# A change to a kernel

A Trainium2 kernel in raw Bass. Each change is traced through the code before it is run; then its result is given, and at the end why.

## The inputs

From the reference program:

~~~python
D_MODEL = 1024
BATCH = 1
SEQ = 1024
DEPTH = 2
MIX_WIDTH = D_MODEL
A_WIDTH = MIX_WIDTH // 2
B_WIDTH = MIX_WIDTH - A_WIDTH
A_HEADS = 8
A_HEAD_DIM = A_WIDTH // A_HEADS
B_HEADS = 8
CHUNK = 128
CONV_WIDTH = 3
IN_COLS = 2 * A_WIDTH + 3 * B_WIDTH
POOL_WINDOWS = (2, 4, 8, 16)
POOL_GROUPS = len(POOL_WINDOWS)
POOL_GROUP_DIM = D_MODEL // POOL_GROUPS
N_GROUPS = 4
EXPERTS_PER_GROUP = 8
N_EXPERTS = N_GROUPS * EXPERTS_PER_GROUP
TOP_K = 2
D_EXPERT = D_MODEL // 2
DISPATCH_BLOCK = 128
EPS = 1e-6
N_EVEN = (DEPTH + 1) // 2
N_ODD = DEPTH // 2
kernel_name = "hybrid_sgu_conv_pool_hmoe_adaln"
_drawn_inputs = setup_inputs
def setup_inputs(seed: int = 0) -> dict:
    key = jax.random.key(seed)
    ks = jax.random.split(key, 24)
    D = D_MODEL
    def nrm(k, shape, scale):
        return jax.random.normal(k, shape, jnp.float32) * scale
    gate_offset = jnp.concatenate([jnp.zeros((2 * D,), jnp.float32), jnp.ones((D,), jnp.float32),
                                   jnp.zeros((2 * D,), jnp.float32), jnp.ones((D,), jnp.float32)])
    return {
        "x": nrm(ks[0], (BATCH, SEQ, D), 1.0),
        "c": nrm(ks[1], (BATCH, D), 1.0),
        "w_ada": nrm(ks[2], (DEPTH, D, 6 * D), 0.25 * D ** -0.5),
        "b_ada": nrm(ks[3], (DEPTH, 6 * D), 0.02) + gate_offset,
        "norm_mix_g": 1.0 + nrm(ks[4], (DEPTH, D), 0.02),
        "norm_ffn_g": 1.0 + nrm(ks[5], (DEPTH, D), 0.02),
        "w_in_even": nrm(ks[6], (N_EVEN, D, IN_COLS), D ** -0.5),
        "sgu_norm_g": 1.0 + nrm(ks[7], (N_EVEN, A_WIDTH), 0.02),
        "w_spatial": nrm(ks[8], (N_EVEN, A_HEADS, CHUNK, CHUNK), CHUNK ** -0.5),
        "b_spatial": 1.0 + nrm(ks[9], (N_EVEN, A_HEADS, CHUNK), 0.02),
        "conv_w": nrm(ks[10], (N_EVEN, CONV_WIDTH, B_WIDTH), CONV_WIDTH ** -0.5),
        "w_out_even": nrm(ks[11], (N_EVEN, MIX_WIDTH, D), MIX_WIDTH ** -0.5),
        "w_pool": nrm(ks[12], (N_ODD, POOL_GROUPS, POOL_GROUP_DIM, POOL_GROUP_DIM), POOL_GROUP_DIM ** -0.5),
        "pool_scale": 1.0 + nrm(ks[13], (N_ODD, D), 0.02),
        "w_group_router": nrm(ks[14], (DEPTH, D, N_GROUPS), D ** -0.5),
        "b_group_router": nrm(ks[15], (DEPTH, N_GROUPS), 0.01),
        "w_expert_router": nrm(ks[16], (DEPTH, D, N_EXPERTS), D ** -0.5),
        "b_expert_router": nrm(ks[17], (DEPTH, N_EXPERTS), 0.01),
        "moe_w_gate": nrm(ks[18], (DEPTH, N_EXPERTS, D, D_EXPERT), D ** -0.5),
        "moe_w_up": nrm(ks[19], (DEPTH, N_EXPERTS, D, D_EXPERT), D ** -0.5),
        "moe_w_down": nrm(ks[20], (DEPTH, N_EXPERTS, D_EXPERT, D), D_EXPERT ** -0.5),
        "final_norm_g": 1.0 + nrm(ks[21], (D,), 0.02),
    }
def setup_inputs(seed=0):
    import zlib
    import numpy as np
    out = dict(_drawn_inputs(seed))
    spreads = {}
    factors = {'sgu_norm_g': 8.575,
     'pool_scale': 10.155,
     'b_group_router': 26.301,
     'b_expert_router': 11.318,
     'final_norm_g': 7.581,
     'norm_ffn_g': 3.132,
     'b_spatial': 4.304}
    for name, (base, spread) in spreads.items():
        noise = np.random.default_rng([zlib.crc32(name.encode()), seed]).standard_normal(out[name].shape)
        drawn = base * np.exp(spread * noise) if base else spread * noise
        out[name] = __import__('jax').numpy.asarray(drawn.astype(out[name].dtype))
    for name, factor in factors.items():
        out[name] = (out[name] * factor).astype(out[name].dtype)
    return out
~~~

## The kernel

This version passes the check below. Parts that the changes do not touch are left out, as marked.

~~~python
import concourse.bass as bass
from concourse import mybir
from contextlib import ExitStack
class Chain:
    def __init__(self, engine, sem):
        self.engine, self.sem, self.count, self.index = engine, sem, 0, None
    def value(self):
        return self.count if self.index is None else self.index * self.per + self.count
    def link(self, ins):
        self.count += 1
        ins.then_inc(self.sem, 1)
        self.engine.wait_ge(self.sem, self.value())
# ... lines 13 to 17 left out
def hybrid_trunk(nc, x, c, w_ada, b_ada, norm_mix_g, norm_ffn_g, w_in_even, sgu_norm_g, w_spatial,
# ... lines 19 to 23 left out
    P = 128
    S, D = x.shape[1], x.shape[2]
    NT, KD = S // P, D // P
    LAYERS = w_ada.shape[0]
    A = D // 2
    KA = A // P
    HEADS = w_spatial.shape[1]
    HD = A // HEADS
    NG, NE = w_group_router.shape[2], w_expert_router.shape[2]
    EG = NE // NG
    FE = moe_w_gate.shape[3]
    KF = FE // P
# ... lines 36 to 46 left out
    CH = 512
    HALF = D // 2
    assert NT == KD == 8 and LAYERS == 2 and P == w_spatial.shape[2] and CH == FE == A
    NMOD = 6
    SH_M, SC_M, G_M, SH_F, SC_F, G_F = range(NMOD)
# ... lines 52 to 66 left out
    with ctx:
        KB = 1024
# ... lines 69 to 71 left out
        Z0 = W0 + 96 * KB
# ... lines 73 to 78 left out
        def at(name, shape, off, dt=F32):
            return nc.alloc_sbuf_tensor_at(name, shape, dt, offset=off)
# ... lines 81 to 88 left out
        xr = at("x_rows", [P, NT, D], X0)
        SLOT = 16 * KB
        SA, SB_, SC, SD, SE, SF = [W0 + i * SLOT for i in range(6)]
# ... lines 92 to 94 left out
        high = [at(f"unit_high{k}", [P, UNIT], SE + 8 * KB * k, F32R) for k in range(len(KINDS))]
        gate_x = at("extra_gate_w", [P, KD, FE], SE)
# ... lines 97 to 103 stand in the diff
        cond = [at(f"cond_w{q}", [P, D], X0 + (16 + 4 * q) * KB) for q in range(CONDS)]
        gain_in = at("gain_row_in", [1, D], T0 + 8 * KB)
        row_kept = at("mod_row", [1, D], T0 + 4 * KB)
        PARTS = [(0, m) for m in range(2, NMOD)] + [(1, m) for m in range(NMOD)]
# ... lines 108 to 110 left out
        GAINED = [n for n, q in enumerate(PARTS) if q in GAIN_OF]
        STORED = [n for n, q in enumerate(PARTS) if q not in ((0, G_M), (0, G_F))]
        PART_BEHIND = {4 + 9 * n // 4: n for n in range(len(PARTS))}
        hT = at("h_columns", [P, KD, S], H0)
        h_lo = at("h_columns_low", [P, KD, S], H0, F32R)
        h_hi = at("h_columns_high", [P, KD, S], SA, F32R)
        RING, HRING = 4, 2
        HI0 = SF + 8 * KB
        piece = [at(f"in_w{q}", [P, KD, P], SC + 4 * q * KB) for q in range(RING)]
        piece_lo = [at(f"in_w_low{q}", [P, KD, P], SC + 4 * q * KB, F32R) for q in range(RING)]
        piece_hi = [at(f"in_w_high{q}", [P, KD, P], HI0 + 4 * q * KB, F32R) for q in range(HRING)]
        PIECES = 4 * KA
# ... lines 123 to 128 left out
        out_parts = [at("out_w0", [P, 4, D], SC), at("out_w4", [P, 2, D], HI0),
                     at("out_w6", [P, 1, D], SD + 4 * KB), at("out_w7", [P, 1, D], T0)]
        out_w = [part[:, q, :] for part, n in zip(out_parts, (4, 2, 1, 1)) for q in range(n)]
        low_parts = [at(f"out_w_low{i}", [P, n, D], o, F32R)
                     for i, (n, o) in enumerate(((4, SC), (2, HI0), (1, SD + 4 * KB), (1, T0)))]
        out_lo = [part[:, q, :] for part, n in zip(low_parts, (4, 2, 1, 1)) for q in range(n)]
# ... lines 135 to 139 left out
        wsT = at("spatial_wT", [P, HEADS, P], Z0)
        bsp = at("spatial_bias", [P, KA, P], SD)
        gv = at("sgu_gain", [P, A], SD + 2 * KB)
        conv_t = at("conv_out", [P, S], T0)
        v_sq = at("v_squares", [P, A], T0 + 4 * KB)
# ... lines 145 to 150 stand in the diff
        b_ffn = [at("ffn_shift_row0", [P, D], H0 + 28 * KB), at("ffn_shift_row1", [P, D], H0 + 12 * KB)]
        tmp_row = [at("modulate_tmp0", [P, D], T0 + 8 * KB), at("modulate_tmp1", [P, D], H0 + 16 * KB)]
# ... lines 153 to 160 left out
        xn = [at(f"xn{s}", [P, D], Z0 + 4 * KB * s) for s in range(2)]
        hTt = [at(f"h_tile_columns{s}", [P, KD, P], Z0 + (8 + 4 * s) * KB) for s in range(2)]
# ... lines 163 to 198 left out
        before = routing("tiles_before", [P, NT + 1, NE])
# ... lines 200 to 218 left out
        ident = small("ident", [P, P])
        ones = small("ones", [P, P])
        lower = small("strictly_before", [P, P])
        vec_rows = at("vector_rows", [P, P], T0)
        vec = small("vector_columns", [P, 64])
        c_e = small("c_exp", [P, KD])
        c_act = small("c_act", [P, KD])
        mod_c = small("mod_columns", [P, 2, KD])
        a_m = small("a_mix", [P, KD])
# ... lines 228 to 235 left out
        X_IN, N_FFN0, N_MIX1, N_FFN1, N_FINAL = range(5)
        ss = small("sum_squares", [P, 5, NT])
        sd = small("root_mean_square", [P, 5, NT])
        rstd = small("rstd", [P, 5, NT])
# ... lines 240 to 251 left out
        eid_f = routing("extra_expert_f", [1, XB + 2])
        extra = [small(f"extra_experts{l}", [1, XB + 2], I32) for l in range(LAYERS)]
# ... lines 254 to 260 stand in the diff
        BANK = [ps[:, i * CH:(i + 1) * CH] for i in range(8)]
# ... lines 262 to 268 stand in the diff
        vec_loaded, const_loaded = sem("vec_loaded"), sem("const_loaded")
        x_loaded = [sem(f"x_loaded{i}") for i in range(4)]
        bias_loaded = [sem(f"bias_loaded{q}") for q in range(2)]
        cond0_loaded = [sem(f"cond0_loaded{q}") for q in range(4)]
        cond_loaded = [sem(f"cond_loaded{q}") for q in range(CONDS)]
        gain_loaded = sem("gain_loaded")
        piece_loaded = [sem(f"piece_loaded{q}") for q in range(RING)]
# ... lines 276 to 283 left out
        consts = sem("consts")
        bands_ready = sem("bands_ready")
# ... lines 286 to 298 stand in the diff
        ws_T, ws_kept, ws_masked = sem("ws_T"), sem("ws_kept"), sem("ws_masked")
        v_done, v_sq_done, v_rs_half, v_ready = sem("v_done"), sem("v_sq_done"), sem("v_rs_half"), sem("v_ready")
# ... lines 301 to 322 left out
        mixed1_done, x_mixed1 = sem("mixed1_done"), sem("x_mixed1")
        out_ready, out_stored = sem("out_ready"), sem("out_stored")
# ... lines 325 to 332 stand in the diff
            return PIECES + 3 + q
        def mix_high(t):
            return PIECES + 2 + (KD + t if t else 0)
        def mix_low(t):
            return PIECES + 2 + (len(LOW_BY_POOL) + t if t else 0)
        def mix_tile(part, t):
            return (yaT if part == 0 else ybT)[:, :, t * P:(t + 1) * P]
        def load_piece(queue, w):
            at_col = col["cbux"[w // KA]] * A + w % KA * P
            queue.dma_start(piece[w % RING][:, :, :], inv[:, :, at_col:at_col + P])\
                 .then_inc(piece_loaded[w % RING], 16)
        @block.sync
# ... lines 345 to 362 stand in the diff
            def part_loads(n):
                l, m = PARTS[n]
                if n >= 2:
                    sp.wait_ge(cond_used, KD * (n - 1))
                sp.dma_start(bias[n % 2][0:1, :], b_ada[l:l + 1, m * D:(m + 1) * D]).then_inc(bias_loaded[n % 2], 16)
                for k in range(KD):
                    if KD * n + k >= CONDS:
                        sp.wait_ge(cond_used, KD * n + k - CONDS + 1)
                    sp.dma_start(cond[k % CONDS][:, :],
                                 w_ada[l].rearrange("(k p) n -> k p n", p=P)[k, :, m * D:(m + 1) * D])\
                      .then_inc(cond_loaded[k % CONDS], 16)
            for l in range(LAYERS):
                sp.dma_start(r_w[l][:, :, 0:NG],
                             w_group_router[l].rearrange("(p k) n -> p k n", p=P)).then_inc(const_loaded, 16)
                sp.dma_start(r_w[l][:, :, NG:NR],
# ... lines 378 to 384 stand in the diff
            sp.dma_start(v_w[:, :, :], inv[:, :, col["v"] * A:(col["v"] + 1) * A]).then_inc(v_loaded, 16)
# ... lines 386 to 390 left out
            sp.wait_ge(proj_done, 8 * KA)
            sp.wait_ge(conv_done, 1)
            ow = w_out_even[0].rearrange("(k p) n -> p k n", p=P)
            for part, q0, n in zip(out_parts, (0, 4, 6, 7), (4, 2, 1, 1)):
                sp.dma_start(part[:, :, :], ow[:, q0:q0 + n, :]).then_inc(out_w_loaded, 16)
# ... lines 396 to 399 left out
            for i in range(4):
                sp.dma_start(xr[:, 2 * i:2 * i + 2, :], xv[:, 2 * i:2 * i + 2, :]).then_inc(x_loaded[i], 16)
            def load_unit(i):
# ... lines 403 to 406 left out
                if kind[0] == "D":
                    src = moe_w_down[l, e].rearrange("(p h k) d -> h p (k d)", p=P, h=2)
                else:
                    src = (moe_w_gate if kind[0] == "G" else moe_w_up)[l, e].rearrange("(p h k) f -> h p (k f)", p=P, h=2)
                sp.dma_start(raw[i % SLOTS][:, :], src[h]).then_inc(unit_loaded[i % SLOTS], 16)
# ... lines 412 to 448 left out
            for dst, src in ((a1b, SC_M), (b1b, SH_M)):
                sp.dma_start(dst[:, :], mod_dram[1][src].partition_broadcast(P)).then_inc(rows1_loaded, 16)
            for dst, src in ((a_ffn[1], SC_F), (b_ffn[1], SH_F)):
                sp.dma_start(dst[:, :], mod_dram[1][src].partition_broadcast(P)).then_inc(ffn1_loaded, 16)
# ... lines 453 to 472 left out
        def _(pool):
# ... lines 474 to 476 left out
            def note(ins, chain=pool_chain):
                made[0] += 1
# ... lines 479 to 485 stand in the diff
            note(g.memset(eps[:, :], EPS))
# ... lines 487 to 495 left out
            note(g.affine_select(out=ident[:, :], in_=ident[:, :], compare_op=ALU.not_equal, fill=1.0,
                                 base=0, pattern=[[-1, P]], channel_multiplier=1))
            note(g.affine_select(out=lower[:, :], in_=lower[:, :], compare_op=ALU.is_ge, fill=0.0,
# ... lines 499 to 505 stand in the diff
            g.sem_inc(acc_init, 1)
            def piece_low(w):
# ... lines 508 to 518 stand in the diff
            pool.wait_ge(ws_kept, 1)
            g.affine_select(out=wsT[:, :, :], in_=wsT[:, :, :], compare_op=ALU.is_ge, fill=0.0, base=0,
# ... lines 521 to 525 left out
            def tile_low(t):
                pool.wait_ge(w_high, mix_high(t))
                for part in range(2):
                    half = slice(part * KA, (part + 1) * KA)
                    last = g.tensor_tensor(y_lo[t % 2][:, half, :], mix_tile(part, t),
                                           y_hi[t % 2][:, half, :].bitcast(F32), ALU.subtract)
                last.then_inc(w_low, 1)
            tile_low(0)
            for q in LOW_BY_POOL:
                pool.wait_ge(w_high, out_high(q))
                g.tensor_tensor(out_lo[q], out_w[q], out_hi[:, q, :].bitcast(F32), ALU.subtract).then_inc(w_low, 1)
# ... lines 537 to 539 left out
            def bands():
# ... lines 541 to 567 left out
                g.sem_inc(bands_ready, 1)
            def gather_rows(l, index, dst, done):
                g.sem_inc(transfers, 1)
                g.indirect_dma_start(out=dst[:, :], out_offset=None, in_=xn_dram[l],
                                     in_offset=bass.IndirectOffsetOnAxis(ap=index, axis=0),
                                     bounds_check=last_token, oob_is_err=False).then_inc(done, 16)
            def scatter_rows(l, index, src, done):
                g.sem_inc(transfers, 1)
                g.indirect_dma_start(out=y_dram[l],
                                     out_offset=bass.IndirectOffsetOnAxis(ap=index, axis=0),
                                     in_=src[:, :], in_offset=None,
                                     bounds_check=last_assignment, oob_is_err=False).then_inc(done, 16)
# ... lines 580 to 588 left out
            for l in range(LAYERS):
# ... lines 590 to 613 left out
                with pool.If(count > 0):
                    g.sem_inc(m["free"], 1)
                    with pool.Fori(0, XB) as j:
                        with pool.If(j < count):
# ... lines 618 to 622 left out
                            g.sem_inc(m["free"], 1)
                g.sem_inc(moe_done, 1)
        @block.scalar
        def _(act):
            a = nc.scalar
            ch = Chain(act, act_chain)
            def root(which, t0, t1):
                return a.activation(sd[:, which, t0:t1], ss[:, which, t0:t1], ACT.Sqrt, bias=eps[:, :], scale=1.0 / D)
# ... lines 631 to 658 stand in the diff
            def part_row(n):
                l, m = PARTS[n]
# ... lines 661 to 665 left out
                else:
                    act.wait_ge(part_summed, n + 1)
                    if l == 0 and m in (G_M, G_F):
                        a.activation(grow[0 if m == G_M else 1][:, :], ROWS[n % 2], ACT.Copy).then_inc(row_out, 1)
                        return
                    act.wait_ge(row_stored, 16 * STORED.index(n)) if STORED.index(n) else None
                    a.activation(row_kept[0:1, :], ROWS[n % 2][0:1, :], ACT.Copy).then_inc(row_out, 1)
                    act.wait_ge(row_out, n + 1)
# ... lines 674 to 692 stand in the diff
                if u == 8 * KA - 4:
                    act.wait_ge(v_loaded, 16)
                    a.activation(v_hi[:, :, :], v_w[:, :, :], ACT.Copy).then_inc(w_high, 1)
            act.wait_ge(ws_T, 1)
            act.wait_ge(conv_done, 1)
            a.activation(wsT[:, :, :], PT.rearrange("p (k q) -> p k q", q=P), ACT.Copy).then_inc(ws_kept, 1)
            act.wait_ge(row_stored, 16 * len(STORED))
            def entry_squares(l, t):
# ... lines 701 to 710 left out
                root(which, t, t + 1).then_inc(n_ss, 1)
            def columns(dst, src):
                return a.activation(dst[:, :, :], src.rearrange("p (k q) -> p k q", q=P), ACT.Copy)
            def entry_columns(l, t):
# ... lines 715 to 718 left out
                columns(hTt[t % 2], PT).then_inc(n_T_kept, 1)
            for k in range(NT):
# ... lines 721 to 723 left out
                a.activation(v_sq[:, :], BANK[k % 2], ACT.Square).then_inc(v_sq_done, 1)
# ... lines 725 to 727 left out
                a.activation(vsd[:, :], vss[:, :], ACT.Sqrt, bias=eps[:, :], scale=1.0 / HD).then_inc(v_rs_half, 1)
# ... lines 729 to 737 left out
            for q in range(KD):
                a.activation(out_hi[:, q, :], out_w[q], ACT.Copy).then_inc(w_high, 1)
# ... lines 740 to 768 left out
            def moe(l):
# ... lines 770 to 797 left out
                with act.If(count > 0):
                    with act.Fori(0, XB) as j:
                        with act.If(j < count):
                            act.wait_ge(m["pe"], 4 * j + 1)
                            columns(xT_x, PT).then_inc(m["act"], 1)
                            act.wait_ge(m["pe"], 4 * j + 2)
                            a.activation(sig[:, :], BANK[0], ACT.Silu).then_inc(m["act"], 1)
# ... lines 805 to 808 left out
            for k in range(NT + 4):
                if k < NT:
                    act.wait_ge(combined, k + 1)
                    ch.link(a.activation(y_in[k % YB][:, 1, :], xr[:, k, :], ACT.Square,
                                         accum_out=ss[:, N_MIX1, k:k + 1]))
                    root(N_MIX1, k, k + 1).then_inc(c_ss, 1)
# ... lines 815 to 829 left out
            for k in range(NT + 2):
                if k < NT:
                    act.wait_ge(combined, NT + k + 1)
                    ch.link(a.activation(y_in[k % YB][:, 1, :], xr[:, k, :], ACT.Square,
                                         accum_out=ss[:, N_FINAL, k:k + 1]))
                    root(N_FINAL, k, k + 1).then_inc(c_ss, 1)
                if k >= 2:
                    act.wait_ge(out_ready, k - 1)
                    act.dma_start(outv[:, k - 2, :], xr[:, k - 2, :]).then_inc(out_stored, 16)
        @block.vector
        def _(dve):
            v = nc.vector
            ch = Chain(dve, dve_chain)
# ... lines 843 to 880 stand in the diff
                if STORED.index(n):
                    dve.wait_ge(row_stored, 16 * STORED.index(n))
                v.scalar_tensor_tensor(out=row_kept[0:1, :], in0=ROWS[n % 2][0:1, :], scalar=GAIN_OF[PARTS[n]][1],
                                       in1=gain_in[0:1, :], op0=ALU.add, op1=ALU.mult).then_inc(row_out, 1)
            def part_sum(n):
# ... lines 886 to 890 left out
                for k in range(KD):
                    dve.wait_ge(cond_loaded[k % CONDS], n * 32 + 16 * (k // CONDS + 1))
                    ch.link(v.scalar_tensor_tensor(out=acc[n % 2][:, :], in0=cond[k % CONDS][:, :],
                                                   scalar=c_act[:, k:k + 1],
                                                   in1=acc[n % 2][:, :] if k else bias[n % 2][:, :],
                                                   op0=ALU.mult, op1=ALU.add))
                    v.sem_inc(cond_used, 1)
                v.sem_inc(acc_ready, 1)
# ... lines 899 to 911 left out
            dve.wait_ge(proj_kept, 6 * KA)
            dve.wait_ge(row_stored, 16 * len(STORED))
            for m in range(KA):
                for half in range(2):
                    u = 6 * KA + 2 * m + half
                    dve.wait_ge(proj_done, u + 1)
                    part = zT[:, m, half * CH:(half + 1) * CH]
                    v.tensor_tensor(part, BANK[u % 4], part, ALU.mult).then_inc(z_kept, 1)
                dve.wait_ge(z_kept, 2 * m + 2)
                conv(m)
            v.sem_inc(conv_done, 1)
            def v_norm(t):
                dve.wait_ge(v_sq_done, t + 1)
                v.tensor_reduce(out=vss[:, :], in_=v_sq[:, :].rearrange("p (h d) -> p h d", d=HD),
                                axis=AX.X, op=ALU.add).then_inc(v_ms_ready, 1)
# ... lines 927 to 930 left out
                dst = v_n[t % 2][:, :].rearrange("p (h d) -> p h d", d=HD)
                ch.link(v.tensor_tensor(dst, BANK[t % 2].rearrange("p (h d) -> p h d", d=HD),
                                        bc(vrs[:, :].unsqueeze(2), [P, HEADS, HD]), ALU.mult))
                v.tensor_tensor(v_n[t % 2][:, :], v_n[t % 2][:, :], gv[:, :], ALU.mult).then_inc(v_ready, 1)
# ... lines 935 to 1106 left out
            def moe(l):
# ... lines 1108 to 1147 left out
                with dve.If(count > 0):
                    xch = Chain(dve, m["chain"])
                    with dve.Fori(0, XB) as j:
                        with dve.If(j < count):
# ... lines 1152 to 1156 left out
                            v.sem_inc(m["dve"], 1)
# ... lines 1158 to 1160 left out
                            v.scalar_tensor_tensor(out=y_o[1][:, :], in0=PA[1], scalar=gate_c[:, :],
                                                   in1=grow[1][:, :], op0=ALU.mult, op1=ALU.mult).then_inc(m["dve"], 1)
            def combine(l, t):
                dve.wait_ge(y_in_loaded[t % YB], 16 * ((l * NT + t) // YB + 1))
                ch.link(v.tensor_tensor(xr[:, t, :], xr[:, t, :], y_in[t % YB][:, 0, :], ALU.add))
                v.tensor_tensor(xr[:, t, :], xr[:, t, :], y_in[t % YB][:, 1, :], ALU.add).then_inc(combined, 1)
            moe(0)
            dve.wait_ge(rows1_loaded, 16 * 3)
            for k in range(NT + 3):
                if k < NT:
                    combine(0, k)
                if 0 <= k - 1 < NT:
# ... lines 1173 to 1180 left out
                    v.tensor_tensor(h_r[t % 2][:, :], h_r[t % 2][:, :], b1b[:, :], ALU.add).then_inc(h_ready, 1)
                if 0 <= k - 3:
                    entry_rows(1, k - 3)
                if 0 <= k - 2 < NT:
# ... lines 1185 to 1188 left out
                    v.tensor_tensor(xr[:, t, :], xr[:, t, :], tmp, ALU.add).then_inc(x_mixed1, 1)
            moe(1)
            dve.wait_ge(final_loaded, 16)
            for k in range(NT + 1):
                if k < NT:
                    combine(1, k)
                if k >= 1:
                    t = k - 1
                    dve.wait_ge(c_ss, NT + t + 1)
                    ch.link(v.reciprocal(rstd[:, N_FINAL, t:t + 1], sd[:, N_FINAL, t:t + 1]))
                    v.scalar_tensor_tensor(out=xr[:, t, :], in0=xr[:, t, :], scalar=rstd[:, N_FINAL, t:t + 1],
                                           in1=grow[0][:, :], op0=ALU.mult, op1=ALU.mult).then_inc(out_ready, 1)
        @block.tensor
        def _(pe):
            mm = nc.tensor.matmul
            def rows_to_columns(dst, src):
                for k in range(KD):
# ... lines 1206 to 1228 stand in the diff
                    pe.wait_ge(row_out, n - 1)
                if n < 2:
                    pe.wait_ge(mod_ready0, 1)
                for half in range(2):
# ... lines 1233 to 1263 stand in the diff
                last = nc.tensor.transpose(PT[:, h * P:(h + 1) * P], ws_raw[:, h, :], ident[:, :])
            last.then_inc(ws_T, 1)
            def entry_T(l, t):
# ... lines 1267 to 1270 left out
                rows_to_columns(PT, xn[t % 2]).then_inc(n_T, 1)
            def entry_logits(l, t):
                pe.wait_ge(n_T_kept, l * NT + t + 1)
                for k in range(KD):
                    last = mm(PL[:, t * NR:(t + 1) * NR], hTt[t % 2][:, k, :], r_w[l][:, k, :],
                              start=k == 0, stop=k == KD - 1)
                last.then_inc(logit_done, 1)
            pe.wait_ge(w_low, PIECES + 1)
            pe.wait_ge(z_kept, 2 * KA)
# ... lines 1280 to 1302 left out
            for k in range(NT + 3):
                if k < NT:
                    pe.wait_ge(w_low, mix_low(k))
                    if k >= 2:
                        pe.wait_ge(x_mixed, k - 1)
                    for half in range(2):
                        dst, cols = PA[1 - k % 2][:, half * CH:(half + 1) * CH], slice(half * CH, (half + 1) * CH)
                        for q in range(KD):
                            if k == 0 and half == 0:
                                if q in LOW_BY_POOL:
                                    pe.wait_ge(w_low, mix_low(0) + LOW_BY_POOL.index(q) + 1)
# ... lines 1314 to 1332 left out
            def gate_unit(n, kind):
                i, k = AT[n, kind], KINDS.index(kind)
                dst, h = BANK[0 if kind[0] == "G" else 1], int(kind[1])
                pe.wait_ge(unit_low, i + 1)
                for j in range(KD // 2):
                    q, cols = h * (KD // 2) + j, slice(j * FE, (j + 1) * FE)
# ... lines 1339 to 1342 left out
            def down_unit(n, kind):
                i, k, h = AT[n, kind], KINDS.index(kind), int(kind[1])
                pe.wait_ge(unit_low, i + 1)
                for half in range(2):
                    for j in range(KF // 2):
                        q, cols = h * (KF // 2) + j, slice(j * D + half * CH, j * D + (half + 1) * CH)
# ... lines 1349 to 1429 left out
            for k in range(NT + 5):
                if 0 <= k - 1 < NT:
# ... lines 1432 to 1435 left out
                    for q in range(KD):
                        g = q // 2
                        part = PA[0][:, q * P:(q + 1) * P]
# ... lines 1439 to 1477 left out
~~~

## The check

Each version is built for the chip and then run in the instruction-level simulator with its race detector on. The run must end, and the outputs must be finite and agree with the reference within bounds. A version can fail by a data race, a semaphore race, a deadlock, NaN or inf, wrong values, a read of memory that it has not written, or a refusal by the build. The simulator fills memory that was never written with NaN and refuses most reads of bytes that still belong to an earlier tile. The race detector takes semaphore waits and drains, with what follows from them, as order. Queue order serves between TensorE's matmuls and transposes, except in the row-tile case below; on another engine it does not order a compute instruction's write after an earlier compute instruction's read, whatever the distance. It also counts as data races, when nothing orders them, two engines on one PSUM bank and 32-partition quadrant, reads included; two matmuls from different row tiles of one tiling mode into one bank and quadrant; and two Pool instructions in which different Q7 cores both read or both write the same 16 partitions, the cores being counted from each operand's start partition. A wait on an engine's compute instruction covers its earlier compute instructions. Most reads of SBUF or PSUM bytes last written under another tensor's name are refused, padding included.

## Change 1, to the kernel above

~~~diff
--- before.py
+++ after.py
@@ -97,7 +97,7 @@
         up_x = at("extra_up_w", [P, KD, FE], SF)
         down_x = at("extra_down_w", [P, KF, D], Z0)
         acc0 = at("cond_acc0", [P, 2 * D], SF)
-        cond0 = [at(f"cond0_w{q}", [P, 2, D], SD + q * 8 * KB) for q in range(4)]
+        cond0 = [at(f"cond0_w{q}", [P, 2 * D], SD + q * 8 * KB) for q in range(4)]
         acc = [at(f"cond_acc{q}", [P, D], X0 + 4 * q * KB) for q in range(2)]
         bias = [at(f"cond_bias{q}", [P, D], X0 + (8 + 4 * q) * KB) for q in range(2)]
         CONDS = 4
@@ -145,6 +145,7 @@
         v_n = [at(f"v_normed{s}", [P, A], T0 + (6 + 2 * s) * KB) for s in range(2)]
         gated = at("gate_tmp", [P, KA * P], T0 + 10 * KB)
         res_t = at("residual_tmp", [P, D], T0 + 12 * KB)
+        x_sq = at("x_squares", [P, D], Z0)
         a1b = at("scale_row1", [P, D], H0)
         b1b = at("shift_row1", [P, D], H0 + 4 * KB)
         a_ffn = [at("ffn_scale_row0", [P, D], H0 + 24 * KB), at("ffn_scale_row1", [P, D], H0 + 8 * KB)]
@@ -254,7 +255,8 @@
         inv_count = small("inverse_counts", [P, REACH])
         vg_mix = vec[:, 0:KD]
         vc = vec[:, KD:2 * KD]
-        NVEC = 2 * KD + 3 * KA
+        NVEC = 2 * KD + 3 * KA + 2 * KD
+        b_col = vec[:, 2 * KD + 3 * KA:NVEC].rearrange("p (m k) -> p m k", k=KD)
         def conv_col(k, m):
             return vec[:, 2 * KD + k * KA + m:2 * KD + k * KA + m + 1]
         ps = ctx.enter_context(nc.psum_tensor("ps", [P, 8 * CH], F32))
@@ -262,7 +264,14 @@
         PA = [ps[:, 0:D], ps[:, D:2 * D]]
         PT = ps[:, 4 * CH:6 * CH]
         ROWS = [PT, ps[:, 6 * CH:8 * CH]]
+        PC = BANK[0]
+        GROUPS = NT // 2
         PM = BANK[6]
+        def x_cols(t, k):
+            return BANK[4 + k // 2][:, (k % 2) * 2 * P + (t % 2) * P:(k % 2) * 2 * P + (t % 2 + 1) * P]
+        def group_cols(k):
+            return BANK[4 + k // 2][:, (k % 2) * 2 * P:(k % 2 + 1) * 2 * P]
+        ORDER = [(0, 0), (1, 0), (0, 1), (1, 1)] + [(w, half) for w in range(2, PIECES) for half in range(2)]
         PL = BANK[7]
         def sem(name):
             return ctx.enter_context(nc.semaphore(name))
@@ -286,13 +295,13 @@
         dve_chain, act_chain, pool_chain = sem("dve_chain"), sem("act_chain"), sem("pool_chain")
         vec_T, vec_ready, c_exp_ready = sem("vec_T"), sem("vec_ready"), sem("c_exp_ready")
         acc_init = sem("acc_init")
-        cond0_used, cond_used = sem("cond0_used"), sem("cond_used")
+        cond_used = sem("cond_used")
         acc0_ready, acc_ready, part_summed = sem("acc0_ready"), sem("acc_ready"), sem("part_summed")
         mod_cols0, mod_ready0 = sem("mod_cols0"), sem("mod_ready0")
         row_out, row_stored = sem("row_out"), sem("row_stored")
         x_ss, x_rstd, x_normed = sem("x_ss"), sem("x_rstd"), sem("x_normed")
-        x_T, x_T_kept = sem("x_T"), sem("x_T_kept")
-        h_act, h_dve, h_pool = sem("h_act"), sem("h_dve"), sem("h_pool")
+        x_T = sem("x_T")
+        h_act, h_dve, h_low = sem("h_act"), sem("h_dve"), sem("h_low")
         w_high, w_low, out_low = sem("w_high"), sem("w_low"), sem("out_low")
         proj_done, proj_kept, z_kept = sem("proj_done"), sem("proj_kept"), sem("z_kept")
         conv_done = sem("conv_done")
@@ -325,8 +334,6 @@
         block = ctx.enter_context(nc.Block())
         def bc(ap, shape):
             return ap.to_broadcast(shape)
-        def h_made(k):
-            return k + (k + 1) // 2 + 1
         inv = w_in_even[0].rearrange("(k p) n -> p k n", p=P)
         col = {"u": 0, "v": 1, "b": 2, "c": 3, "x": 4}
         def out_high(q):
@@ -345,18 +352,17 @@
         def _(sp):
             sp.dma_start(vec_rows[0:KD, :], norm_mix_g[0].rearrange("(m p) -> m p", p=P)).then_inc(vec_loaded, 16)
             sp.dma_start(vec_rows[KD:2 * KD, :], c[0].rearrange("(m p) -> m p", p=P)).then_inc(vec_loaded, 16)
-            sp.dma_start(vec_rows[2 * KD:NVEC, :],
+            sp.dma_start(vec_rows[2 * KD:2 * KD + 3 * KA, :],
                          conv_w[0].rearrange("k (m p) -> (k m) p", p=P)).then_inc(vec_loaded, 16)
+            sp.dma_start(vec_rows[2 * KD + 3 * KA:NVEC, :],
+                         b_ada[0, 0:2 * D].rearrange("(m p) -> m p", p=P)).then_inc(vec_loaded, 16)
+            ada0 = w_ada[0].rearrange("(k p) n -> k p n", p=P)
+            for k in range(KD):
+                if k >= 4:
+                    sp.wait_ge(acc0_ready, k - 3)
+                sp.dma_start(cond0[k % 4][:, :], ada0[k, :, 0:2 * D]).then_inc(cond0_loaded[k % 4], 16)
             for i in range(4):
                 sp.dma_start(xr[:, 2 * i:2 * i + 2, :], xv[:, 2 * i:2 * i + 2, :]).then_inc(x_loaded[i], 16)
-            sp.wait_ge(acc_init, 1)
-            sp.dma_start(acc0[0:1, :], b_ada[0:1, 0:2 * D]).then_inc(cond0_loaded[0], 16)
-            ada0 = w_ada[0].rearrange("(k p) n -> p k n", p=P)
-            for q in range(4):
-                sp.dma_start(cond0[q][:, :, :], ada0[:, 2 * q:2 * q + 2, 0:D]).then_inc(cond0_loaded[q], 16)
-            for q in range(4):
-                sp.wait_ge(cond0_used, q + 1)
-                sp.dma_start(cond0[q][:, :, :], ada0[:, 2 * q:2 * q + 2, D:2 * D]).then_inc(cond0_loaded[q], 16)
             for w in range(RING):
                 load_piece(sp, w)
             sp.dma_start(ws_raw[:, :, :], w_spatial[0].rearrange("h t s -> t h s")).then_inc(ws_loaded, 16)
@@ -378,7 +384,7 @@
                              w_expert_router[l].rearrange("(p k) n -> p k n", p=P)).then_inc(const_loaded, 16)
                 sp.dma_start(r_b[l][:, 0:NG], b_group_router[l].partition_broadcast(P)).then_inc(const_loaded, 16)
                 sp.dma_start(r_b[l][:, NG:NR], b_expert_router[l].partition_broadcast(P)).then_inc(const_loaded, 16)
-            sp.wait_ge(acc_init, 2)
+            sp.wait_ge(acc_init, 1)
             for n in range(len(PARTS)):
                 part_loads(n)
             sp.wait_ge(part_summed, len(PARTS))
@@ -479,7 +485,6 @@
                 ins.then_inc(chain, 1)
             def settle():
                 pool.wait_ge(pool_chain, made[0])
-            g.memset(acc0[:, :], 0.0).then_inc(acc_init, 1)
             note(g.memset(ident[:, :], 0.0))
             note(g.memset(ones[:, :], 1.0))
             note(g.memset(lower[:, :], 1.0))
@@ -499,7 +504,7 @@
                                  base=-1, pattern=[[1, P]], channel_multiplier=-1))
             settle()
             g.sem_inc(consts, 1)
-            pool.wait_ge(x_T, NT)
+            pool.wait_ge(x_T, GROUPS)
             for q in range(2):
                 note(g.memset(bias[q][:, :], 0.0))
             settle()
@@ -508,11 +513,7 @@
                 pool.wait_ge(w_high, w + 1)
                 g.tensor_tensor(piece_lo[w % RING][:, :, :], piece[w % RING][:, :, :],
                                 piece_hi[w % HRING][:, :, :].bitcast(F32), ALU.subtract).then_inc(w_low, 1)
-            piece_low(0)
-            for k in range(1, KD, 2):
-                pool.wait_ge(h_dve, h_made(k))
-                g.tensor_tensor(h_lo[:, k, :], hT[:, k, :], h_hi[:, k, :].bitcast(F32), ALU.subtract).then_inc(h_pool, 1)
-            for w in range(1, PIECES):
+            for w in range(PIECES):
                 piece_low(w)
             pool.wait_ge(w_high, PIECES + 1)
             g.tensor_tensor(v_lo[:, :, :], v_w[:, :, :], v_hi[:, :, :].bitcast(F32), ALU.subtract).then_inc(w_low, 1)
@@ -631,28 +632,38 @@
             act.wait_ge(vec_ready, 1)
             a.activation(c_e[:, :], vc, ACT.Exp, scale=-1.0).then_inc(c_exp_ready, 1)
             act.wait_ge(consts, 1)
-            for t in range(NT):
-                act.wait_ge(x_loaded[t // 2], 16)
-                ch.link(a.activation(hT[:, t, :], xr[:, t, :], ACT.Square, accum_out=ss[:, X_IN, t:t + 1]))
-            root(X_IN, 0, NT).then_inc(x_ss, 1)
-            act.wait_ge(x_rstd, 1)
-            for t in range(NT):
-                a.activation(xr[:, t, :], xr[:, t, :], ACT.Copy, scale=rstd[:, X_IN, t:t + 1]).then_inc(x_normed, 1)
-            for t in range(NT):
-                act.wait_ge(x_T, t + 1)
-                src = PT if t % 2 == 0 else PA[1]
-                a.activation(hT[:, :, t * P:(t + 1) * P], src.rearrange("p (k q) -> p k q", q=P), ACT.Copy)\
-                 .then_inc(x_T_kept, 1)
-            act.wait_ge(x_T_kept, NT)
+            def x_squares(i):
+                act.wait_ge(x_loaded[i], 16)
+                for t in (2 * i, 2 * i + 1):
+                    ch.link(a.activation(x_sq[:, :], xr[:, t, :], ACT.Square, accum_out=ss[:, X_IN, t:t + 1]))
+                root(X_IN, 2 * i, 2 * i + 2).then_inc(x_ss, 1)
+            def h_high(g):
+                cols = slice(2 * g * P, 2 * (g + 1) * P)
+                act.wait_ge(x_T, g + 1)
+                if g == 0:
+                    act.wait_ge(mod_ready0, 1)
+                for b in range(KD // 2):
+                    for k in (2 * b, 2 * b + 1):
+                        last = a.activation(h_hi[:, k, cols], group_cols(k), ACT.Identity, scale=a_m[:, k:k + 1],
+                                            bias=mod_c[:, SH_M, k:k + 1])
+                    if b % 2:
+                        for k in (2 * b, 2 * b + 1):
+                            last = a.activation(hT[:, k, cols], group_cols(k), ACT.Identity, scale=a_m[:, k:k + 1],
+                                                bias=mod_c[:, SH_M, k:k + 1])
+                    last.then_inc(h_act, 1)
             def piece_high(w):
                 act.wait_ge(piece_loaded[w % RING], 16 * (w // RING + 1))
                 a.activation(piece_hi[w % HRING][:, :, :], piece[w % RING][:, :, :], ACT.Copy).then_inc(w_high, 1)
-            act.wait_ge(mod_ready0, 1)
+            x_squares(0)
+            x_squares(1)
+            h_high(0)
+            x_squares(2)
+            h_high(1)
+            x_squares(3)
             piece_high(0)
-            for k in range(KD):
-                a.activation(h_hi[:, k, :], hT[:, k, :], ACT.Identity, scale=a_m[:, k:k + 1],
-                             bias=mod_c[:, SH_M, k:k + 1]).then_inc(h_act, 1)
             piece_high(1)
+            h_high(2)
+            h_high(3)
             def load_gain(i):
                 src = GAIN_OF[PARTS[GAINED[i]]][0]
                 act.dma_start(gain_in[0:1, :], src).then_inc(gain_loaded, 16)
@@ -674,19 +685,18 @@
                 act.dma_start(mod_dram[l][m:m + 1, :], row_kept[0:1, :]).then_inc(row_stored, 16)
             load_gain(0)
             dst = (zT, ybT, yaT)
-            for u in range(8 * KA):
-                m, half = u % (2 * KA) // 2, u % 2
+            for u, (w, half) in enumerate(ORDER):
                 if u < 6 * KA:
                     act.wait_ge(proj_done, u + 1)
-                    a.activation(dst[u // (2 * KA)][:, m, half * CH:(half + 1) * CH], BANK[u % 4], ACT.Copy)\
+                    a.activation(dst[w // KA][:, w % KA, half * CH:(half + 1) * CH], BANK[u % 4], ACT.Copy)\
                      .then_inc(proj_kept, 1)
                 if half:
                     act.wait_ge(proj_done, u + 1)
-                    if u // 2 + RING < PIECES:
-                        act.wait_ge(w_low, u // 2 + 1)
-                        load_piece(act, u // 2 + RING)
-                    if u // 2 + HRING < PIECES:
-                        piece_high(u // 2 + HRING)
+                    if w + RING < PIECES:
+                        act.wait_ge(w_low, w + 1)
+                        load_piece(act, w + RING)
+                    if w + HRING < PIECES:
+                        piece_high(w + HRING)
                 n = PART_BEHIND.get(u)
                 if n is not None:
                     part_row(n)
@@ -843,38 +853,51 @@
             dve.wait_ge(consts, 1)
             ch.link(v.reciprocal(inv_count[:, :], inv_count[:, :]))
             dve.wait_ge(vec_T, 1)
-            v.tensor_copy(vec[:, 0:NVEC], PM[:, 0:NVEC]).then_inc(vec_ready, 1)
+            v.tensor_copy(vec[:, 0:NVEC], PC[:, 0:NVEC]).then_inc(vec_ready, 1)
             dve.wait_ge(c_exp_ready, 1)
             ch.link(v.tensor_scalar(c_e[:, :], c_e[:, :], 1.0, None, ALU.add))
             ch.link(v.reciprocal(c_e[:, :], c_e[:, :]))
             ch.link(v.tensor_tensor(c_act[:, :], c_e[:, :], vc, ALU.mult))
-            for j in range(2):
-                part = acc0[:, j * D:(j + 1) * D]
-                for q in range(4):
-                    if j == 0 and q == 1:
-                        dve.wait_ge(x_ss, 1)
-                        v.reciprocal(rstd[:, X_IN, :], sd[:, X_IN, :]).then_inc(x_rstd, 1)
-                    dve.wait_ge(cond0_loaded[q], 16 * j + (16 if q else 32))
-                    for i in range(2):
-                        ch.link(v.scalar_tensor_tensor(out=part, in0=cond0[q][:, i, :],
-                                                       scalar=c_act[:, 2 * q + i:2 * q + i + 1],
-                                                       in1=part, op0=ALU.mult, op1=ALU.add))
-                    v.sem_inc(cond0_used, 1)
-                v.sem_inc(acc0_ready, 1)
+            def x_rows(i):
+                dve.wait_ge(x_ss, i + 1)
+                ch.link(v.reciprocal(rstd[:, X_IN, 2 * i:2 * i + 2], sd[:, X_IN, 2 * i:2 * i + 2]))
+                for t in (2 * i, 2 * i + 1):
+                    v.tensor_scalar(xr[:, t, :], xr[:, t, :], rstd[:, X_IN, t:t + 1], None, ALU.mult).then_inc(x_normed, 1)
+            def h_rest(g):
+                cols = slice(2 * g * P, 2 * (g + 1) * P)
+                for b in range(KD // 2):
+                    dve.wait_ge(h_act, 4 * g + b + 1)
+                    ks = (2 * b, 2 * b + 1)
+                    if b % 2 == 0:
+                        for k in ks:
+                            v.tensor_scalar(hT[:, k, cols], group_cols(k), a_m[:, k:k + 1], mod_c[:, SH_M, k:k + 1],
+                                            ALU.mult, ALU.add).then_inc(h_dve, 1)
+                    for k in ks:
+                        if b % 2 == 0:
+                            dve.wait_ge(h_dve, 4 * g + b + k % 2 + 1)
+                        v.tensor_tensor(h_lo[:, k, cols], hT[:, k, cols], h_hi[:, k, cols].bitcast(F32), ALU.subtract)\
+                         .then_inc(h_low, 1)
+            for k in range(KD):
+                dve.wait_ge(cond0_loaded[k % 4], 16 * (k // 4 + 1))
+                if k == 0:
+                    v.tensor_scalar(acc0[:, :], cond0[0][:, :], c_act[:, 0:1], None, ALU.mult).then_inc(acc0_ready, 1)
+                else:
+                    dve.wait_ge(acc0_ready, k)
+                    v.scalar_tensor_tensor(out=acc0[:, :], in0=cond0[k % 4][:, :], scalar=c_act[:, k:k + 1],
+                                           in1=acc0[:, :], op0=ALU.mult, op1=ALU.add).then_inc(acc0_ready, 1)
+            x_rows(0)
             dve.wait_ge(mod_cols0, 1)
-            ch.link(v.tensor_copy(mod_c[:, :, :], PM[:, 0:2 * KD].rearrange("p (m k) -> p m k", k=KD)))
+            ch.link(v.tensor_tensor(mod_c[:, :, :], PC[:, 0:2 * KD].rearrange("p (m k) -> p m k", k=KD), b_col, ALU.add))
             ch.link(v.scalar_tensor_tensor(out=a_m[:, :], in0=mod_c[:, SC_M, :], scalar=1.0, in1=vg_mix,
                                            op0=ALU.add, op1=ALU.mult))
             v.sem_inc(mod_ready0, 1)
-            dve.wait_ge(x_T_kept, NT)
-            for k in range(KD):
-                dve.wait_ge(h_act, k + 1)
-                v.tensor_scalar(hT[:, k, :], hT[:, k, :], a_m[:, k:k + 1], mod_c[:, SH_M, k:k + 1],
-                                ALU.mult, ALU.add).then_inc(h_dve, 1)
-                if k % 2 == 0:
-                    dve.wait_ge(h_dve, h_made(k))
-                    v.tensor_tensor(h_lo[:, k, :], hT[:, k, :], h_hi[:, k, :].bitcast(F32), ALU.subtract)\
-                     .then_inc(h_dve, 1)
+            x_rows(1)
+            h_rest(0)
+            x_rows(2)
+            h_rest(1)
+            x_rows(3)
+            h_rest(2)
+            h_rest(3)
             def gained_row(n):
                 i = GAINED.index(n)
                 dve.wait_ge(gain_loaded, 16 * (i + 1))
@@ -1206,23 +1229,27 @@
                     last = nc.tensor.transpose(dst[:, k * P:(k + 1) * P], src[:, k * P:(k + 1) * P], ident[:, :])
                 return last
             pe.wait_ge(consts, 1)
-            pe.wait_ge(vec_loaded, 16 * 3)
-            nc.tensor.transpose(PM[:, 0:NVEC], vec_rows[0:NVEC, :], ident[0:NVEC, 0:NVEC]).then_inc(vec_T, 1)
-            for t in range(NT):
-                pe.wait_ge(x_normed, t + 1)
-                if t >= 2:
-                    pe.wait_ge(x_T_kept, t - 1)
-                rows_to_columns(PT if t % 2 == 0 else PA[1], xr[:, t, :]).then_inc(x_T, 1)
-            def to_columns(col, rows_):
-                for k in range(KD):
-                    last = mm(PM[:, col * KD + k:col * KD + k + 1], rows_[:, k * P:(k + 1) * P], ones[:, 0:1],
-                              start=True, stop=True)
-                return last
+            pe.wait_ge(vec_loaded, 16 * 4)
+            nc.tensor.transpose(PC[:, 0:NVEC], vec_rows[0:NVEC, :], ident[0:NVEC, 0:NVEC]).then_inc(vec_T, 1)
+            def x_columns(g):
+                for t in (2 * g, 2 * g + 1):
+                    pe.wait_ge(x_normed, t + 1)
+                    for k in range(KD):
+                        if g and t % 2 == 0 and k % 2 == 0:
+                            b = k // 2
+                            pe.wait_ge(h_act, 4 * (g - 1) + b + 1)
+                            if b % 2 == 0:
+                                pe.wait_ge(h_dve, 4 * (g - 1) + b + 2)
+                        last = nc.tensor.transpose(x_cols(t, k), xr[:, t, k * P:(k + 1) * P], ident[:, :])
+                last.then_inc(x_T, 1)
+            x_columns(0)
             pe.wait_ge(vec_ready, 1)
-            for m in range(2):
-                pe.wait_ge(acc0_ready, m + 1)
-                last = to_columns(m, acc0[:, m * D:(m + 1) * D])
+            pe.wait_ge(acc0_ready, KD)
+            for m in range(2 * KD):
+                last = mm(PC[:, m:m + 1], acc0[:, m * P:(m + 1) * P], ones[:, 0:1], start=True, stop=True)
             last.then_inc(mod_cols0, 1)
+            x_columns(1)
+            x_columns(2)
             def sum_part(n):
                 pe.wait_ge(acc_ready, n + 1)
                 if n >= 2:
@@ -1233,31 +1260,28 @@
                     last = mm(ROWS[n % 2][:, half * CH:(half + 1) * CH], ones[:, :],
                               acc[n % 2][:, half * CH:(half + 1) * CH], start=True, stop=True)
                 last.then_inc(part_summed, 1)
-            def project(w):
+            def project(u):
+                w, half = ORDER[u]
                 pe.wait_ge(w_low, w + 1)
-                for half in range(2):
-                    u = 2 * w + half
-                    if u >= 4:
-                        done = u - 3
-                        pe.wait_ge(*((proj_kept, done) if done <= 6 * KA else (z_kept, done - 6 * KA)))
-                    tokens = slice(half * CH, (half + 1) * CH)
-                    for k in range(KD):
-                        if u == 0:
-                            if k % 2:
-                                pe.wait_ge(h_pool, k // 2 + 1)
-                            else:
-                                pe.wait_ge(h_dve, h_made(k) + 1)
-                        w_hi, w_lo = piece_hi[w % HRING][:, k, :], piece_lo[w % RING][:, k, :]
-                        mm(BANK[u % 4], w_hi, h_hi[:, k, tokens], start=k == 0, stop=False)
-                        mm(BANK[u % 4], w_hi, h_lo[:, k, tokens], start=False, stop=False)
-                        last = mm(BANK[u % 4], w_lo, h_hi[:, k, tokens], start=False, stop=k == KD - 1)
-                    last.then_inc(proj_done, 1)
-                    if u in PART_BEHIND:
-                        sum_part(PART_BEHIND[u])
-            pe.wait_ge(x_T_kept, NT)
+                if u >= 4:
+                    done = u - 3
+                    pe.wait_ge(*((proj_kept, done) if done <= 6 * KA else (z_kept, done - 6 * KA)))
+                tokens = slice(half * CH, (half + 1) * CH)
+                for k in range(KD):
+                    if u in (0, 2):
+                        pe.wait_ge(h_low, (2 * half + 1) * KD + k + 1)
+                    w_hi, w_lo = piece_hi[w % HRING][:, k, :], piece_lo[w % RING][:, k, :]
+                    mm(BANK[u % 4], w_hi, h_hi[:, k, tokens], start=k == 0, stop=False)
+                    mm(BANK[u % 4], w_hi, h_lo[:, k, tokens], start=False, stop=False)
+                    last = mm(BANK[u % 4], w_lo, h_hi[:, k, tokens], start=False, stop=k == KD - 1)
+                last.then_inc(proj_done, 1)
+                if u in PART_BEHIND:
+                    sum_part(PART_BEHIND[u])
             pe.wait_ge(mod_ready0, 1)
-            for w in range(PIECES):
-                project(w)
+            for u in range(2 * PIECES):
+                if u == 1:
+                    x_columns(3)
+                project(u)
             pe.wait_ge(ws_loaded, 16)
             pe.wait_ge(row_out, len(PARTS))
             for h in range(HEADS):
~~~

### Trace

1. Hunks in order.
- `cond0` becomes four `[P, 2 * D]` slots of 8 KiB at SD.
- `x_sq` is new at Z0, 4 KiB.
- `NVEC` grows by 16; `b_col` is a view of `vec`.
- `PC` is BANK[0]; `GROUPS` is NT // 2; `x_cols` and `group_cols` map onto banks 4 to 7; `ORDER` interleaves the first two pieces.
- Semaphores: `cond0_used`, `x_T_kept`, `h_pool` go; `h_low` comes.
- `h_made` goes.
- Sync: a fourth `vec_rows` load, `cond0` loads paced by `acc0_ready`, `acc_init` target 1.
- Pool: the `acc0` memset goes, the wait becomes `x_T >= GROUPS`, the odd-k `h_lo` work goes.
- Scalar: `x_squares`, `h_high`, then the loop over `ORDER`.
- Vector: `x_rows`, `h_rest`, a new `acc0` chain.
- Tensor: `x_columns`, `project(u)`, with `x_columns(3)` moved inside the project loop.

2. `vec`. NVEC = 16 + 12 + 16 = 44, inside `small("vector_columns", [P, 64])`. Rows 0:8, 8:16, 16:28 and 28:44 are filled by four DMAs, and `pe.wait_ge(vec_loaded, 16 * 4)` waits for the full total of 64. The transpose reads 44 rows against `ident[0:NVEC, 0:NVEC]`, so every row is written.

3. `cond0` ring. For k = 4 sync waits `acc0_ready >= 1`, and the instruction that read slot 0 is the one that raises it to 1. For k = 7 it waits 4, matching slot 3. Vector waits `16 * (k // 4 + 1)`, so 16 then 32, and the second load is issued only after the first was consumed. The semaphore cannot mix two loads in flight.

4. `acc0` without its memset. k = 0 writes all of `acc0` with `tensor_scalar`. Each later k waits `acc0_ready >= k` before reading it, and Tensor waits `KD` = 8. This covers the same-engine read-after-write hazard on VectorE that the Trainium skill warns of. The bias row is now added through `b_col` when `mod_c` is formed.

5. `x_sq` at Z0. Each Square goes through `ch.link`, which waits for it, so successive writes to `x_sq` are ordered. Nothing reads it. Where `zT` lies is left out; its first writer is a later activation on the same engine, after linked writes.

6. PSUM sharing of banks 4 to 7. Could Scalar and Vector meet in one bank? `h_high` takes bank 4 + b and then raises `h_act`; Vector reads a bank only for b = 0 and 2, after `4 * g + b + 1`, while Scalar moves on to another bank. Tensor refills bank 4 + b for g after `h_act` at `4 * (g - 1) + b + 1`, and for even b after `h_dve` at `4 * (g - 1) + b + 2`. Vector raises `h_dve` four times per group, two for b = 0 and two for b = 2, so the targets 2 and 4 match. No collision remains there.

7. `h_lo` counts. Eight increments per group. Half 0 waits `8 + k + 1`, meaning groups 0 and 1; half 1 waits `24 + k + 1`, meaning all four groups. For even b the subtraction waits `4 * g + b + k % 2 + 1`: for b = 2, k = 5 that is 4g + 4, the second write of that bank. For odd b, Scalar's hT writes precede `h_act`. These agree.

8. Can Tensor get through its first project? Tensor issues `x_columns(0)`, the `PC` matmuls, `x_columns(1)`, `x_columns(2)`, then waits `mod_ready0`. Each `x_columns` raises `x_T` once, through `last.then_inc(x_T, 1)`, so `x_T` reaches 3. The loop is

`if u == 1: x_columns(3)` followed by `project(u)`.

At u = 0 the test is false, so `project(0)` comes first. ORDER[0] is (0, 0), and the first line to wait is `pe.wait_ge(w_low, w + 1)`, that is `w_low >= 1`.

9. Who raises `w_low` to 1? The first increment printed is in `piece_low(0)` on Pool. Before that loop Pool's queue holds `pool.wait_ge(x_T, GROUPS)`, then the `bias` memsets, `settle()` and `g.sem_inc(acc_init, 1)`. GROUPS = 8 // 2 = 4. The loop `for w in range(PIECES): piece_low(w)` follows that wait in the same instruction stream, so no subtraction can start before it.

10. Does any other line raise `w_low` or `x_T`? The other printed `w_low` increments are `v_lo`, `tile_low` and `out_lo`, all later in Pool's stream. `x_T` is raised only in `x_columns`. Pool therefore waits for the fourth `x_T`, which Tensor will give only after `project(0)`, and `project(0)` waits for Pool. That is a two-engine cycle: `x_T` stands at 3, `w_low` at 0.

11. Could the first three groups fail to arrive, making the stop come elsewhere? `x_columns(2)` waits `x_normed` 5 and 6 from `x_rows(2)`, which needs `x_ss >= 3`. Scalar does `x_squares(2)` between `h_high(0)` and `h_high(1)`, and `h_high(1)` needs only `x_T >= 2`. Vector does `x_rows(2)` after `h_rest(0)`. Everything reaches this point. Scalar then passes `x_squares(3)`, both `piece_high` calls and `h_high(2)`, and stops in `h_high(3)` at `x_T >= 4`. Vector stops in `h_rest(3)`. Sync stops at `acc_init >= 1` if it gets that far.

12. The remaining `ORDER` uses, briefly. w = 0 finishes at u = 2 and w = 1 at u = 3, and `if half:` reloads by w, so the ring stays in step. `sum_part` starts at u = 4, after `x_columns(3)` in program order, and `acc_ready` puts it behind `h_rest(3)`. None of this is reached.

13. Weighing. The accesses up to the stop appear ordered by waits. The cycle of steps 8 to 10 does not depend on timing: it is in the program order of Tensor and Pool on every schedule. The forecast is that the run stops with Tensor at `w_low >= 1` and Pool at `x_T >= 4`, a deadlock.

Verdict before the run: it deadlocks (chance of passing: 3 in 100).

### Result

The version deadlocked.

~~~text
DeadlockException: Deadlock detected!
simulate(): machine quiescent with 31 timeline(s) still parked — deadlock:
  core 0 I-1427: parked on SemWait { wait: SyncWait { sync_type: semaphore, id: 162, ant_name: Some("x_T"), wait_mode: sem_ge_imm, wait_value: Some(4), wait_reg: None }, receive_overhead_ns: 35 }
  core 0 I-2107: parked on SemWait { wait: SyncWait { sync_type: semaphore, id: 162, ant_name: Some("x_T"), wait_mode: sem_ge_imm, wait_value: Some(4), wait_reg: None }, receive_overhead_ns: 8 }
[cut]
~~~

## Trying a fix

Steps 8 to 10 found this cycle: the message's `x_T` wait at 4 is Pool's `pool.wait_ge(x_T, GROUPS)`, and `project(0)` needs `w_low >= 1`. The other line at value 4 is likely Scalar's `h_high(3)`. The rest is cut. `piece_low(0)` must precede Pool's wait.

~~~diff
--- before.py
+++ after.py
@@ -505,4 +505,9 @@
             settle()
             g.sem_inc(consts, 1)
+            def piece_low(w):
+                pool.wait_ge(w_high, w + 1)
+                g.tensor_tensor(piece_lo[w % RING][:, :, :], piece[w % RING][:, :, :],
+                                piece_hi[w % HRING][:, :, :].bitcast(F32), ALU.subtract).then_inc(w_low, 1)
+            piece_low(0)
             pool.wait_ge(x_T, GROUPS)
             for q in range(2):
@@ -510,9 +515,5 @@
             settle()
             g.sem_inc(acc_init, 1)
-            def piece_low(w):
-                pool.wait_ge(w_high, w + 1)
-                g.tensor_tensor(piece_lo[w % RING][:, :, :], piece[w % RING][:, :, :],
-                                piece_hi[w % HRING][:, :, :].bitcast(F32), ALU.subtract).then_inc(w_low, 1)
-            for w in range(PIECES):
+            for w in range(1, PIECES):
                 piece_low(w)
             pool.wait_ge(w_high, PIECES + 1)
~~~

Scalar reaches `piece_high(0)` with `x_T` at 2, so Pool can raise `w_low` to 1 and Tensor can pass `project(0)` and issue `x_columns(3)`. The bias memsets and the `cond` loads still wait for `x_T >= 4`, and `w_low` keeps its count and order. The remaining risk lies in what the deadlock hid: left-out tensor placements and the later accesses of the new order. The printed counts agree, so a pass is more likely than not. Chance of passing: 85 in 100.

The patched version passed the check.

The run confirms that moving `piece_low(0)` ahead of Pool's wait removes the deadlock and that nothing hidden behind it fails in the simulator; the patched version was not run on a chip. It cures the fault and adds no order beyond the cycle's removal, since `x_T` reaches 4 only after `project(0)`, which needs `piece_low(0)` anyway. Calling `x_columns(3)` before `project(0)` would also break the cycle, but gives up the interleaving.

## Why change 1 failed

The rule comes from the code: each engine keeps its program order, so a wait whose increment is queued behind another engine's wait cannot be met before that one is. Where that other wait in turn needs an increment queued behind the first, neither can ever be met. In the old kernel the transposes of all eight tiles preceded `project`, so Pool's wait for NT could be met before any `piece_low` was needed.

A chip would hang as well; the Trainium skill's hang-debugging page lists unsatisfiable semaphore waits as a cause of hangs.

The trace in hindsight. The forecast of a deadlock was right, and steps 8 to 10 decided it. The account in steps 10 and 11 of where Pool and Scalar stop fits the message.

Step 5 rested partly on the left-out place of `zT`. The orderings closed in steps 2 to 7 also stand in the patched version, whose run on the simulator raised no objection to them. The trace named no second fault, and none showed. It did not work out which `xr` tiles `bias` and `cond` cover: `bias` lies over tiles 2 and 3, `cond` over tiles 4 to 7. Through `acc_init`, Pool's full wait also keeps the `cond` loads off tiles 6 and 7 until `x_columns(3)` has read them, and the patched version keeps that wait.

To carry over. When a change moves an increment of a semaphore behind other work on its engine, find every wait whose count needs that increment and check that the work now ahead of it does not need, directly or through other engines, anything queued after such a wait. Before such a wait is moved or lowered, check by addresses which later writes it also protects.
